# A change to a kernel

A Trainium2 kernel in Tile for eight cores. Each change is traced through the code before it is run; then its result is given, and at the end why.

## The inputs

From the reference program:

~~~python
D_MODEL = 1024
BATCH = 1
SEQ = 256
DEPTH = 1
GRID_W = 64
CTX_LEN = 256
N_MOD = 6
EPS = 1e-6
HGRN_HEADS = 8
HGRN_DK = 128
HGRN_DV = 128
HGRN_W = HGRN_HEADS * HGRN_DK
HGRN_CHUNK = 64
ATT_HEADS = 8
ATT_KV_HEADS = 2
ATT_GROUPS = ATT_HEADS // ATT_KV_HEADS
HEAD_DIM = 128
ATT_W = ATT_HEADS * HEAD_DIM
KV_W = ATT_KV_HEADS * HEAD_DIM
ROPE_AXIS_DIM = HEAD_DIM // 2
ROPE_THETA = 10000.0
Q_BLOCK = 128
N_BRANCH = 2
N_EXPERTS = 32
TOP_K = 4
D_EXPERT = 1024
SWIGLU_LIMIT = 7.0
SWIGLU_ALPHA = 1.702
IN_SIZES = (HGRN_W, HGRN_W, HGRN_W, HGRN_W, HGRN_W, ATT_W, KV_W, KV_W, D_MODEL, D_MODEL)
IN_COLS = sum(IN_SIZES)
kernel_name = "hybrid_hgrn2_gqa_moe_dit_layer"
_drawn_inputs = setup_float32
def setup_float32(seed: int = 0) -> dict:
    key = jax.random.key(0)
    ks = jax.random.split(key, 24)
    f32 = jnp.float32
    D = D_MODEL
    def nrm(k, shape, scale):
        return jax.random.normal(k, shape, f32) * scale
    return {
        "x": nrm(ks[0], (BATCH, SEQ, D), 1.0),
        "c": nrm(ks[1], (BATCH, D), 1.0),
        "ctx": nrm(ks[2], (BATCH, CTX_LEN, D), 1.0),
        "c_ctx": nrm(ks[3], (D,), 1.0),
        "w_mod": nrm(ks[4], (DEPTH, D, N_MOD * D), 0.5 * D ** -0.5),
        "b_mod": nrm(ks[5], (DEPTH, N_MOD * D), 0.02),
        "norm_g": 1.0 + nrm(ks[6], (DEPTH, 4, D), 0.05),
        "w_in": nrm(ks[7], (DEPTH, D, IN_COLS), D ** -0.5),
        "hgrn_lb": nrm(ks[8], (2, DEPTH + 1, HGRN_W), 0.1) + jnp.arange(DEPTH + 1, dtype=f32)[None, :, None],
        "hgrn_norm_g": 1.0 + nrm(ks[9], (DEPTH, HGRN_DV), 0.05),
        "qk_norm_g": 1.0 + nrm(ks[10], (DEPTH, 2, HEAD_DIM), 0.05),
        "w_branch": nrm(ks[11], (DEPTH, N_BRANCH, HGRN_W, D), HGRN_W ** -0.5),
        "w_out": nrm(ks[12], (DEPTH, D, D), D ** -0.5),
        "router_w": nrm(ks[13], (DEPTH, D, N_EXPERTS), D ** -0.5),
        "router_b": nrm(ks[14], (DEPTH, N_EXPERTS), 0.01),
        "w_up": nrm(ks[15], (DEPTH, N_EXPERTS, D, 2 * D_EXPERT), D ** -0.5),
        "b_up": nrm(ks[16], (DEPTH, N_EXPERTS, 2 * D_EXPERT), 0.02),
        "w_down": nrm(ks[17], (DEPTH, N_EXPERTS, D_EXPERT, D), D_EXPERT ** -0.5),
        "b_down": nrm(ks[18], (DEPTH, N_EXPERTS, D), 0.02),
    }
def setup_float32(seed=0):
    import zlib
    import numpy as np
    out = dict(_drawn_inputs(seed))
    spreads = {}
    factors = {'qk_norm_g': 4.889, 'router_b': 2.841, 'b_up': 8.0, 'b_down': 8.0}
    for name, (base, spread) in spreads.items():
        noise = np.random.default_rng([zlib.crc32(name.encode()), seed]).standard_normal(out[name].shape)
        drawn = base * np.exp(spread * noise) if base else spread * noise
        out[name] = __import__('jax').numpy.asarray(drawn.astype(out[name].dtype))
    for name, factor in factors.items():
        out[name] = (out[name] * factor).astype(out[name].dtype)
    return out
def setup_inputs():
    return {k: jnp.asarray(v).astype(jnp.bfloat16) for k, v in setup_float32(0).items()}
~~~

## The kernel

This version passes the check below. Parts that the changes do not touch are left out, as marked.

~~~python
from contextlib import ExitStack
import numpy as np
import ml_dtypes
from concourse import mybir, bass
A = mybir.ActivationFunctionType
O = mybir.AluOpType
AX = mybir.AxisListType
BF = mybir.dt.bfloat16
F32 = mybir.dt.float32
I32 = mybir.dt.int32
G8 = [list(range(8))]
ALL = ("core_a", "core_b", "hbm")
CAP = 96
def input_shard_spec():
    return {
        "hgrn_lb": (None, None, ALL),
        "w_branch": (None, None, None, ALL),
        "w_out": (None, ALL, None),
        "w_up": (None, ALL, None, None),
        "b_up": (None, ALL, None),
        "w_down": (None, ALL, None, None),
    }
def _consts():
    p = np.arange(128)
    ident = np.eye(128)
    iota = np.tile(np.arange(128), (128, 1))
    triu = (p[:, None] < p[None, :]).astype(np.float64)
    R = np.zeros((128, 128))
    for h in range(2):
        for i in range(32):
            R[h * 64 + i, h * 64 + 32 + i] = -1.0
            R[h * 64 + 32 + i, h * 64 + i] = 1.0
    bfc = np.concatenate([ident, iota, triu, R.T], axis=1).astype(ml_dtypes.bfloat16)
    inv = 10000.0 ** (-np.arange(0, 64, 2, dtype=np.float32) / 64.0)
    ang = np.zeros((128, 64), np.float32)
# ... lines 36 to 41 left out
    c = np.arange(32)
    same = (s[:, None] // 16) == (c[None, :] // 16)
    mF = same & (s[:, None] <= c[None, :])
    mB = same & (s[:, None] >= c[None, :])
    m = np.stack([mF, mF, mB, mB], axis=1).reshape(128, 128).astype(np.int32)
    return bfc, fc, m
def kernel(tc, ins, outs):
    nc = tc.nc
    V, S, PE, PO, SY = nc.vector, nc.scalar, nc.tensor, nc.gpsimd, nc.sync
# ... lines 51 to 57 left out
    class Pinned:
        def __init__(self, eng):
            self.eng = eng
        def __getattr__(self, name):
            f = getattr(self.eng, name)
            return lambda *a, **k: tc.keep_in_program_order(f(*a, **k))
    VP, SP_, PEP = Pinned(V), Pinned(S), Pinned(PE)
    chain = []
    pace = [3]
    def bulk(out_ap, in_ap, depth=None):
        d = SY.dma_start(out=out_ap, in_=in_ap)
        depth = depth or pace[0]
        if len(chain) >= depth:
            tc.add_manual_dep(
                d.ins, chain[-depth].ins.name,
                mybir.DependencyInfo(mybir.DependencyClass.Sync, mybir.DependencyReason.DATA),
                reason="pace",
            )
        chain.append(d)
        return d
    def bc(ap, shape):
        return ap.to_broadcast(shape)
    with tc.sbuf_pool(name="per", bufs=1, side="left") as per, tc.sbuf_pool(name="ew01", bufs=1, side="left") as ew01, ExitStack() as esL:
        unit = [None] * 8
        for i in range(5):
            unit[i] = ew01.tile([128, 8192], BF, name=f"un{i}")
        UP = [(0, 1), (3, 4), (6, 7), (1, 2)]
        DN = [2, 5, 0, 3]
        def wup(e, k, mt):
            t = unit[UP[e][k // 4]]
            return t[:, (k % 4) * 2048 + mt * 128 : (k % 4) * 2048 + (mt + 1) * 128]
        def wdn(e, j, h):
            return unit[DN[e]][:, j * 1024 + h * 512 : j * 1024 + (h + 1) * 512]
        def load_up(e):
            su = ins["w_up"][0, e].rearrange("(k p) n -> p k n", p=128)
            for k in range(8):
                t = unit[UP[e][k // 4]]
                for h in range(2):
                    bulk(t[:, (k % 4) * 2048 + h * 1024 : (k % 4) * 2048 + (h + 1) * 1024], su[:, k, h * 1024 : (h + 1) * 1024])
        def load_down(e):
            sd = ins["w_down"][0, e].rearrange("(k p) n -> p k n", p=128)
            for k in range(8):
                bulk(unit[DN[e]][:, k * 1024 : (k + 1) * 1024], sd[:, k, :])
        cb = per.tile([128, 512], BF, name="cb")
        ident, iota, triu, rotT = cb[:, 0:128], cb[:, 128:256], cb[:, 256:384], cb[:, 384:512]
        ones = per.tile([128, 128], BF, name="ones")
        V.memset(ones[:], 1.0)
        cst = per.tile([128, 2], F32, name="cst")
        V.memset(cst[:, 0:1], 1e-6)
        V.memset(cst[:, 1:2], 1.0)
        eps, one = cst[:, 0:1], cst[:, 1:2]
        pT = per.tile([128, 87], F32, name="pT")
        bupT = per.tile([128, 64], F32, name="bupT")
        mg1 = per.tile([128, 8], F32, name="mg1")
        sc2 = per.tile([128, 8], F32, name="sc2")
        sh2 = per.tile([128, 8], F32, name="sh2")
        mg5 = per.tile([128, 8], F32, name="mg5")
        rw = per.tile([128, 8, 32], BF, name="rw")
        rb = per.tile([1, 32], BF, name="rb")
        bdn = per.tile([32, 1024], BF, name="bdn")
        xTr = per.tile([128, 8, 32], BF, name="xTr")
        x1 = per.tile([128, 8, 32], F32, name="x1")
        bdT = per.tile([128, 256], BF, name="bdT")
        tok = per.tile([128, 2, 1024], BF, name="tok")
        cwl = per.tile([128, 8], F32, name="cwl")
        def rstd_of(pool, o_ap, ssq_ap, n, shape, nm, tag=None):
            l = pool.tile(shape, F32, name=nm, tag=tag or nm)
            S.activation(l[:], ssq_ap, A.Ln, scale=1.0 / n, bias=eps[0 : shape[0], :])
            S.activation(o_ap, l[:], A.Exp, scale=-0.5)
        with tc.sbuf_pool(name="mix", bufs=1, side="right") as mp, ExitStack() as es2, ExitStack() as es1, tc.psum_pool(name="ps", bufs=1) as pp:
            p2 = es2.enter_context(tc.sbuf_pool(name="p2", bufs=1, side="right"))
            p1 = es1.enter_context(tc.sbuf_pool(name="p1", bufs=1, side="right"))
            NB = {"h": 3, "a": 2, "c": 3}
            def bank(shape, dt=F32, name="bk", tag="c"):
                return pp.tile(shape, dt, name=name, tag=tag, bufs=NB[tag])
            wsrc = per.tile([128, 512], BF, name="wsrc")
            V.memset(wsrc[:], 0.0)
            def warm(n, tag="c", bk=None):
                t = (bk or bank)([128, 512], name="warm", tag=tag)
                for i in range(n):
                    PEP.matmul(t[:], wsrc[:, 0:128], wsrc[:], start=True, stop=True)
            cc2 = mp.tile([128, 2, 8], BF, name="cc2")
# ... lines 140 to 142 left out
            xr = [p1.tile([128, 1024], BF, name=f"xr{b}") for b in range(4)]
            wma = p1.tile([128, 8, 256], BF, name="wma")
# ... lines 145 to 149 left out
            prow = mp.tile([87, 128], BF, name="prow")
# ... lines 151 to 156 left out
            def load_w(nm, off, tile_=None, lo=0):
                t = tile_ if tile_ is not None else p2.tile([128, 8, 128], BF, name=nm)
                bulk(t[:, :, lo : lo + 128], wi3[:, :, bass.ds(off, 128)])
                return t
            wff = load_w("wff", 2048 + pid * 128)
            wfb = load_w("wfb", 3072 + pid * 128)
            wv = p2.tile([128, 8, 256], BF, name="wv")
# ... lines 164 to 167 left out
            wq = load_w("wq", pid * 128)
            wg = load_w("wg", 4096 + pid * 128)
            wgt = p2.tile([128, 8, 256], BF, name="wgt")
            load_w("wgt", 6656 + pid * 128, wgt, 0)
            load_w("wgt", 7680 + pid * 128, wgt, 128)
            fct = mp.tile([128, 128], F32, name="fct")
            S.dma_start(out=fct[:], in_=fc_d[:, :])
            msk = mp.tile([128, 128], I32, name="msk")
            S.dma_start(out=msk[:], in_=m_d[:, :])
            wmb = p2.tile([128, 8, 512], BF, name="wmb")
            for h in range(2):
                bulk(wmb[:, 4 * h : 4 * h + 4, :], wm[:, 4 * h : 4 * h + 4, bass.ds(2048 + pid * 512, 512)])
            wbr = mp.tile([128, 2, 8, 128], BF, name="wbr")
            for h in range(2):
                bulk(wbr[:, h], ins["w_branch"][0, h].rearrange("(k p) n -> p k n", p=128))
            wout = mp.tile([128, 1024], BF, name="wout")
            bulk(wout[:], ins["w_out"][0])
            xrow = mp.tile([32, 1024], BF, name="xrow")
# ... lines 186 to 188 left out
            brow = mp.tile([64, 128], BF, name="brow")
            PO.dma_start(out=brow[:], in_=ins["b_up"][0].rearrange("e (t p) -> (e t) p", p=128))
            PO.dma_start(out=bdn[:], in_=ins["b_down"][0])
            pace[0] = 4
            load_up(0)
            load_down(0)
            pace[0] = 3
            load_up(1)
            warm(9)
            cs = mp.tile([128, 2, 8], F32, name="cs")
            V.tensor_scalar_max(cs[:], cc2[:], -40.0)
# ... lines 200 to 202 left out
            sT = mp.tile([128, 8, 2], BF, name="sT")
            V.tensor_tensor(sT[:].rearrange("p k s -> p s k"), cs[:], cc2[:], O.mult)
            pm = bank([128, 2, 2])
            for j in range(2):
                for k in range(8):
                    PE.matmul(pm[:, j, :], wma[:, k, j * 128 : (j + 1) * 128], sT[:, k, :], start=k == 0, stop=k == 7)
            ma = mp.tile([128, 4], F32, name="ma")
            V.tensor_copy(ma[:], pm[:].rearrange("p j s -> p (j s)"))
            mA = mp.tile([128, 8, 4], F32, name="mA")
            with tc.collective(replica_groups=G8, shared_outs=[mA[:]], sems=1) as cc:
                (recv,) = cc.sems
                inc = cc.remote_dma_broadcast_einops(mA[:], ma[:], remote_sem=recv, repeat="R p f -> S p R f")
                cc.wait_inc(recv, inc, acquire=[mA[:]])
            warm(20)
            ssq = mp.tile([128, 4], F32, name="ssq")
            rs = mp.tile([128, 4], F32, name="rs")
            rl = mp.tile([128, 4], F32, name="rl")
            dhi = p1.tile([128, 4, 128], BF, name="dhi")
            dlo = p1.tile([128, 4, 128], BF, name="dlo")
            ssh = mp.tile([128, 2], F32, name="ssh")
            for b in range(4):
                jk = p1.tile([128, 1024], BF, name="jk", tag="jk", bufs=2)
# ... lines 225 to 234 left out
                S.activation(rs[:, c2], rl[:, c2], A.Exp, scale=-0.5)
                V.tensor_scalar_mul(dhi[:, b, :], ident, rs[:, c2])
                V.scalar_tensor_tensor(dlo[:, b, :], ident, rs[:, c2], dhi[:, b, :], O.mult, O.subtract)
            pps = bank([128, 87], BF, name="pps")
            PE.transpose(pps[:], prow[:], ident[0:87, 0:87])
            V.tensor_copy(pT[:], pps[:])
            bmT, ngT = pT[:, 0:48], pT[:, 48:80]
            mA16 = mA[:].rearrange("p r (j s) -> p (r j) s", s=2)
            sh0 = mp.tile([128, 8, 2], F32, name="sh0")
            sc0 = mp.tile([128, 8, 2], F32, name="sc0")
# ... lines 245 to 247 left out
            u = p2.tile([128, 8, 512], BF, name="u")
            uf = p1.tile([128, 8, 512], F32, name="uf")
            ul = p1.tile([128, 8, 512], BF, name="ul")
            for k in range(8):
                px = bank([128, 512], name="px", tag="hachacha"[k])
                for b in range(4):
                    PE.matmul(px[:, b * 128 : (b + 1) * 128], xr[b][:, k * 128 : (k + 1) * 128], dhi[:, b, :], start=True, stop=False)
                    PE.matmul(px[:, b * 128 : (b + 1) * 128], xr[b][:, k * 128 : (k + 1) * 128], dlo[:, b, :], start=False, stop=True)
                for s_, c_ in ((1, slice(0, 256)), (0, slice(256, 512))):
                    if k % 2 == 0:
# ... lines 258 to 264 left out
            g2T = mp.tile([128, 2], F32, name="g2T")
            lbr = pT[:, 80:84].rearrange("p (d l) -> p d l", l=2)
            dlt = mp.tile([128, 2], F32, name="dlt")
# ... lines 268 to 278 left out
            vtok = mp.tile([128, 4, 256], BF, name="vtok")
            pvs = []
            def vproj(b2):
                pv = bank([128, 2, 256], name="pv")
                pvs.append(pv)
                for bb in range(2):
                    b = 2 * b2 + bb
                    for k in range(8):
                        PEP.matmul(pv[:, bb, :], u[:, k, b * 128 : (b + 1) * 128], wv[:, k, :], start=k == 0, stop=k == 7)
# ... lines 288 to 299 left out
            gk = p3.tile([128, 2, 512], F32, name="gk")
            kk_ = p3.tile([128, 2, 512], BF, name="kk")
            SB = 260
            cumL = p3.tile([128, 660], F32, name="cumL")
            cumC = p3.tile([128, 660], F32, name="cumC")
            onesf = p3.tile([128, 256], F32, name="onesf")
# ... lines 306 to 309 left out
            ge = [p3.tile([128, 512], F32, name=f"ge{d}") for d in range(2)]
            gl = [p3.tile([128, 512], F32, name=f"gl{d}") for d in range(2)]
            QE16 = p3.tile([128, 2, 256], BF, name="QE16")
            KE16 = p3.tile([128, 2, 256], BF, name="KE16")
            PO.memset(QE16[:], 0.0)
            PO.memset(KE16[:], 0.0)
            sel = p3.tile([128, 2, 2, 32], F32, name="sel")
            PO.memset(sel[:], 0.0)
            rotf = p3.tile([128, 128], F32, name="rotf")
            PO.tensor_copy(rotf[:], rotT)
            cosT = p3.tile([128, 4, 64], F32, name="cosT")
            sinT = p3.tile([128, 4, 64], F32, name="sinT")
# ... lines 322 to 339 left out
            qT = mp.tile([128, 256], BF, name="qT")
# ... lines 341 to 346 left out
            def expo(h, eng):
                W = 2 * h
                nb = 256 // W
                ref = cumL[:, h - 1 : h - 1 + 2 * (SB + 1)].rearrange("p (d x) -> p d x", d=2)[:, :, 0:256].rearrange("p d (n w) -> p d n w", w=W)[:, :, :, 0:1]
                D = p3.tile([128, 2, nb, W], F32, name=f"D{h}", tag="D", bufs=3)
                eng.tensor_tensor(D[:], latv.rearrange("p d (n w) -> p d n w", w=W), bc(ref, [128, 2, nb, W]), O.subtract)
                Dt[h] = D
            expo(64, PO)
            expo(32, PO)
            nr = p3.tile([128, 2], F32, name="nr")
            VP.tensor_scalar_mul(nr[:, 0:1], cumL[:, 127:128], -1.0)
            VP.tensor_scalar_mul(nr[:, 1:2], cumL[:, SB + 128 : SB + 129], -1.0)
            dC = p3.tile([128, 2, 256], BF, name="dC")
            SP_.activation(dC[:, 0, :], cumC[:, 0:256], A.Exp, scale=-1.0, bias=cumC[:, 255:256])
            SP_.activation(dC[:, 1, :], cumC[:, SB : SB + 256], A.Exp)
            kd = p3.tile([128, 2, 256], BF, name="kd")
            qk2 = p3.tile([128, 768], BF, name="qk2")
            qg = p3.tile([128, 768], F32, name="qg")
# ... lines 365 to 381 left out
            E128 = p3.tile([128, 2, 256], BF, name="E128", tag="E", bufs=3)
# ... lines 383 to 386 left out
            kdT = p3.tile([128, 4, 128], BF, name="kdT")
# ... lines 388 to 392 left out
            rqk = p3.tile([128, 768], F32, name="rqk")
# ... lines 394 to 398 left out
            rs_ = p3.tile([128, 2, 256], F32, name="rs_")
# ... lines 400 to 404 left out
            for j in range(2):
                for k in range(8):
                    PEP.matmul(pg[:, j, :], wgt[:, k, j * 128 : (j + 1) * 128], u[:, k, 256:512], start=k == 0, stop=k == 7)
            SP_.activation(vtok[:, 2:4, :], pvs[1][:], A.Copy)
            dL = p3.tile([128, 2, 256], BF, name="dL")
            qd = p3.tile([128, 2, 256], BF, name="qd")
            def levels(h):
                E_ = p3.tile([128, 2, 256 // (2 * h), 2 * h], BF, name=f"E{h}", tag="E", bufs=3)
                D = Dt[h]
                SP_.activation(E_[:, :, :, h:], D[:, :, :, h:], A.Exp)
                SP_.activation(E_[:, :, :, 0:h], D[:, :, :, 0:h], A.Exp, scale=-1.0)
                return E_
            def sig_a(e, in_ap):
                SP_.activation(e, in_ap, A.Exp, scale=-1.0)
            def sig_b(o_ap, e):
                SP_.activation(e, e, A.Ln, bias=one)
                SP_.activation(o_ap, e, A.Exp, scale=-1.0)
            att = bank([128, 2, 256], name="att", tag="h")
            QE, KE = {}, {}
            def prods(h, Ef):
                QE[h] = p3.tile([128, 2, 256], BF, name=f"QE{h}", tag="QE", bufs=2)
                KE[h] = p3.tile([128, 2, 256], BF, name=f"KE{h}", tag="KE", bufs=2)
                VP.tensor_tensor(QE[h][:], Ef, qb2, O.mult)
                VP.tensor_tensor(KE[h][:], Ef, kl, O.mult)
            def cross(h):
                W = 2 * h
                for n in range(256 // W):
                    base = n * W
                    b, p0 = base // 128, base % 128
                    PEP.matmul(att[p0 : p0 + h, b, base + h : base + W], KE[h][:, 0, base : base + h], QE[h][:, 0, base + h : base + W], start=True, stop=True)
                    PEP.matmul(att[p0 + h : p0 + W, b, base : base + h], KE[h][:, 1, base + h : base + W], QE[h][:, 1, base : base + h], start=True, stop=True, tile_position=(0, p0 + h))
# ... lines 436 to 443 left out
                psc = bank([128, 512], name="psc", tag="a")
                pscs.append(psc)
                PEP.matmul(psc[:], qg[:, 512 + tb * 128 : 512 + (tb + 1) * 128], qg[:, 0:512], start=True, stop=True)
            pgr = bank([128, 256], name="pgr")
            for k in range(8):
                PEP.matmul(pgr[:], wg[:, k, :], u[:, k, 256:512], start=k == 0, stop=k == 7)
            prods(64, E64[:].rearrange("p d n w -> p d (n w)"))
            cross(64)
            E32 = levels(32)
# ... lines 453 to 455 left out
            prods(32, E32[:].rearrange("p d n w -> p d (n w)"))
            cross(32)
            E16 = levels(16)
            pmb = bank([128, 4], name="pmb")
            for j in range(4):
                for k in range(8):
                    PEP.matmul(pmb[:, j : j + 1], wmb[:, k, j * 128 : (j + 1) * 128], sT[:, k, 0:1], start=k == 0, stop=k == 7)
            mb = mp.tile([128, 4], F32, name="mb")
            mB = mp.tile([128, 8, 4], F32, name="mB")
            with tc.collective(replica_groups=G8, shared_outs=[mB[:]], sems=1) as cc:
                (recv,) = cc.sems
                SP_.activation(mb[:], pmb[:], A.Copy)
                inc = cc.remote_dma_broadcast_einops(mB[:], mb[:], remote_sem=recv, repeat="R p f -> S p R f")
                cc.wait_inc(recv, inc, acquire=[mB[:]])
            paT = p3.tile([128, 4, 256], BF, name="paT")
            mx = [p3.tile([128, 1], F32, name=f"mx{tb}") for tb in range(2)]
            sm = [p3.tile([128, 1], F32, name=f"sm{tb}") for tb in range(2)]
            pr = [p3.tile([128, 512], BF, name=f"pr{tb}") for tb in range(2)]
            def softmax(tb):
                VP.reduce_max(mx[tb][:], pscs[tb][:], axis=AX.X)
                VP.tensor_scalar_mul(mx[tb][:], mx[tb][:], -(128.0**-0.5))
                SP_.activation(pr[tb][:], pscs[tb][:], A.Exp, scale=128.0**-0.5, bias=mx[tb][:], accum_out=sm[tb][:])
            def softmax2(tb):
                VP.reciprocal(sm[tb][:], sm[tb][:])
                VP.tensor_scalar_mul(pr[tb][:], pr[tb][:], sm[tb][:])
                ptp = bank([128, 4, 128], BF, name="ptp")
                for sb in range(4):
                    PEP.transpose(ptp[:, sb, :], pr[tb][:, sb * 128 : (sb + 1) * 128], ident)
                return ptp
            softmax(0)
            Ep = p3.tile([128, 2, 256], BF, name="Ep")
            En = p3.tile([128, 2, 256], BF, name="En")
# ... lines 488 to 491 left out
                ks = slice(0, 16) if d == 0 else slice(16, 32)
                VP.tensor_tensor(QE16[:, d, :].rearrange("p (n w) -> p n w", w=32)[:, :, qs], E16[:, d, :, qs], qT[:].rearrange("p (n w) -> p n w", w=32)[:, :, qs], O.mult)
                VP.tensor_tensor(KE16[:, d, :].rearrange("p (n w) -> p n w", w=32)[:, :, ks], E16[:, d, :, ks], kl[:, d, :].rearrange("p (n w) -> p n w", w=32)[:, :, ks], O.mult)
            softmax(1)
            SP_.activation(En[:], Dv, A.Exp, scale=-1.0)
            ptp = softmax2(0)
            VP.tensor_scalar_min(eg, eg, 2.0**60)
            VP.tensor_copy(paT[:, :, 0:128], ptp[:])
            sge = gl[0][:, 0:256]
            sig_a(sge, pgr[:])
            ptp = softmax2(1)
            VP.tensor_scalar_min(sge, sge, 2.0**60)
            VP.tensor_copy(paT[:, :, 128:256], ptp[:])
            gs = p3.tile([128, 256], F32, name="gs")
            sig_b(gs[:], sge)
# ... lines 507 to 509 left out
            oaT = mp.tile([128, 256], BF, name="oaT")
            SP_.activation(oaT[:], poa[:], A.Copy)
            SP_.activation(dL[:, 0, :], cumL[:, 0:256], A.Exp)
            SP_.activation(dL[:, 1, :], cumL[:, SB : SB + 256], A.Exp, scale=-1.0, bias=cumL[:, SB + 256 : SB + 257])
# ... lines 514 to 518 left out
            QEd = p3.tile([128, 2, 256], BF, name="QEd")
            KEd = p3.tile([128, 2, 256], BF, name="KEd")
# ... lines 521 to 528 left out
                    base = n * 32
                    b, p0 = base // 128, base % 128
                    PEP.matmul(dia[p0 : p0 + 32, d, b, :], KEd[:, d, base : base + 32], QEd[:, d, base : base + 32], start=True, stop=True, tile_position=(0, p0))
            warm(3)
            Sst = p3.tile([128, 2, 128], BF, name="Sst")
            SP_.activation(Sst[:], Sp[:], A.Copy)
            attT = p3.tile([128, 2, 256], BF, name="attT")
            SP_.activation(attT[:], att[:], A.Copy)
            VP.copy_predicated(sel[:].rearrange("p d b c -> p (d b c)"), msk[:], dia[:].rearrange("p d b c -> p (d b c)"))
            s2 = p3.tile([128, 2, 32], F32, name="s2")
            VP.tensor_tensor(s2[:], sel[:, 0], sel[:, 1], O.add)
            for b in range(2):
# ... lines 541 to 544 left out
            po = bank([128, 256], name="po", tag="h")
            for d in range(2):
                PEP.matmul(po[:], Sst[:, d, :], qd[:, d, :], start=d == 0, stop=False)
            for b in range(2):
                PEP.matmul(po[:], vtok[:, 2 + b, 0:128], attT[:, b, :], start=False, stop=b == 1)
            VP.scalar_tensor_tensor(gs[:], gs[:], pT[:, 84:85], pgr[:], O.mult, O.mult)
            warm(2)
            osq = p3.tile([128, 256], BF, name="osq")
            SP_.activation(osq[:], po[:], A.Square)
            pso = bank([128, 256], name="pso", tag="h")
            PEP.matmul(pso[:], ones[:], osq[:], start=True, stop=True)
            VP.tensor_tensor(gs[:], gs[:], po[:], O.mult)
            ro = p3.tile([128, 256], F32, name="ro")
# ... lines 558 to 560 left out
            ohT = mp.tile([128, 256], BF, name="ohT")
            VP.tensor_tensor(ohT[:], gs[:], ro[:], O.mult)
            sgo = mp.tile([128, 2, 256], BF, name="sgo")
# ... lines 564 to 567 left out
            oag = p4.tile([128, 8, 256], BF, name="oag")
            ohg = p4.tile([128, 8, 256], BF, name="ohg")
            with tc.collective(replica_groups=G8, shared_outs=[oag[:], ohg[:]], sems=2) as cc:
                for g_, oT, sem in ((oag, oaT, cc.sems[0]), (ohg, ohT, cc.sems[1])):
                    inc = cc.remote_dma_broadcast_einops(g_[:], oT[:], remote_sem=sem, repeat="R p f -> S p R f")
                    cc.wait_inc(sem, inc, acquire=[g_[:]])
            def branch(bi, g_, nm, tag):
                py_ = bank([128, 256], name=nm, tag=tag)
                for h in range(8):
                    PE.matmul(py_[:], wbr[:, bi, h, :], g_[:, h, :], start=h == 0, stop=h == 7)
                return py_
            pya = branch(1, oag, "pya", "a")
            warm(6)
            ya = p4.tile([128, 256], BF, name="ya")
            V.tensor_tensor(ya[:], pya[:], sgo[:, 1, :], O.mult)
            pyh = branch(0, ohg, "pyh", "h")
            yb = p4.tile([128, 256], BF, name="yb")
            V.tensor_tensor(yb[:], pyh[:], sgo[:, 0, :], O.mult)
            V.tensor_tensor(yb[:], yb[:], ya[:], O.add)
            snd = p4.tile([128, 8, 8, 32], BF, name="snd")
            for m2 in range(4):
# ... lines 589 to 594 left out
                if m2 % 2 == 0:
                    S.activation(o_ap, i_ap, A.Copy)
                else:
                    V.tensor_copy(o_ap, i_ap)
            warm(7)
            rcv = p4.tile([128, 8, 256], BF, name="rcv")
            with tc.collective(replica_groups=G8, shared_outs=[rcv[:]], sems=1) as cc:
                (recv,) = cc.sems
                inc = cc.remote_dma_broadcast_einops(rcv[:], snd[:].rearrange("p s m j -> p s (m j)"), remote_sem=recv, rearrange="R P S F -> S P R F")
                cc.wait_inc(recv, inc, acquire=[rcv[:]])
            ew23 = esL.enter_context(tc.sbuf_pool(name="ew23", bufs=1, side="left", reuse_waits="tile"))
            for i in range(5, 8):
                unit[i] = ew23.tile([128, 8192], BF, name=f"un{i}")
            load_down(1)
            load_up(2)
            pxt = bank([128, 8, 32], BF, name="pxt")
            for k in range(8):
                PE.transpose(pxt[:, k, :], xrow[:, k * 128 : (k + 1) * 128], ident[0:32, 0:32])
            V.tensor_copy(xTr[:], pxt[:])
            pbu = bank([128, 64], BF, name="pbu")
            PE.transpose(pbu[:], brow[:], ident[0:64, 0:64])
            V.tensor_copy(bupT[:], pbu[:])
            mBf = p4.tile([128, 32], F32, name="mBf")
            V.tensor_tensor(mBf[:], mB[:].rearrange("p r j -> p (r j)"), bmT[:, 16:48], O.add)
            V.tensor_tensor(mg1[:], mBf[:, 0:8], ngT[:, 8:16], O.mult)
            V.tensor_copy(sh2[:], mBf[:, 8:16])
            V.scalar_tensor_tensor(sc2[:], mBf[:, 16:24], 1.0, ngT[:, 16:24], O.add, O.mult)
            V.tensor_tensor(mg5[:], mBf[:, 24:32], ngT[:, 24:32], O.mult)
            pz_t = bank([128, 256], name="pz", tag="a")
            for r in range(8):
                PE.matmul(pz_t[:], ident, rcv[:, r, :], start=r == 0, stop=r == 7)
            pz = pz_t[:].rearrange("p (m t) -> p m t", t=32)
            def row_rstd(pool, src, nm, pspool=None):
                sq = pool.tile([128, 8, 32], BF, name=nm + "q")
                S.activation(sq[:], src, A.Square)
                pz_ = bank([128, 32], name="psr")
                for m in range(8):
                    PE.matmul(pz_[:], ones[:], sq[:, m, :], start=m == 0, stop=m == 7)
                r_ = pool.tile([128, 32], F32, name=nm + "r")
                rstd_of(pool, r_[:], pz_[:], 1024.0, [128, 32], nm + "l")
                return bc(r_[:].unsqueeze(1), [128, 8, 32])
            def colb(t):
                return bc(t[:].unsqueeze(2), [128, 8, 32])
            warm(3)
            r1 = row_rstd(p4, pz, "z1")
            t1 = p4.tile([128, 8, 32], F32, name="t1")
            V.tensor_tensor(t1[:], pz, colb(mg1), O.mult)
            V.tensor_tensor(t1[:], t1[:], r1, O.mult)
            V.tensor_tensor(x1[:], t1[:], xTr[:], O.add)
            warm(4)
            r2 = row_rstd(p4, x1[:], "z2")
            tT = p4.tile([128, 8, 32], F32, name="tT")
            V.tensor_tensor(tT[:], x1[:], colb(sc2), O.mult)
            V.tensor_tensor(tT[:], tT[:], r2, O.mult)
            V.tensor_tensor(tT[:], tT[:], colb(sh2), O.add)
            tb16 = p4.tile([128, 8, 32], BF, name="tb16")
            V.tensor_copy(tb16[:], tT[:])
            tlo = p4.tile([128, 8, 32], BF, name="tlo")
            V.tensor_tensor(tlo[:], tT[:], tb16[:], O.subtract)
            plg = bank([16, 2, 32], name="plg", tag="h")
            for b in range(2):
                for q in range(2):
                    for k in range(8):
                        PEP.matmul(plg[:, b, :], (tb16, tlo)[q][:, k, b::2], rw[:, k, :], start=q == 0 and k == 0, stop=False)
                PE.matmul(plg[:, b, :], ones[0:1, 0:16], rb[:], start=False, stop=True)
            tro = p4.tile([16, 2, 1024], BF, name="tro")
            for b in range(2):
                ptr = bank([16, 1024], BF, name="ptr")
                for k in range(8):
                    PEP.transpose(ptr[:, k * 128 : (k + 1) * 128], tb16[:, k, b::2], ident)
                if b == 0:
                    S.activation(tro[:, b, :], ptr[:], A.Copy)
                else:
                    V.tensor_copy(tro[:, b, :], ptr[:])
            warm(6)
            lg = p4.tile([16, 2, 32], F32, name="lg")
            V.tensor_copy(lg[:], plg[:])
            m8 = p4.tile([16, 2, 8], F32, name="m8")
            for b in range(2):
                V.max(m8[:, b, :], lg[:, b, :])
            ex = p4.tile([16, 2, 32], F32, name="ex")
            V.tensor_tensor(ex[:], lg[:], bc(m8[:, :, 0:1], [16, 2, 32]), O.subtract)
            S.activation(ex[:], ex[:], A.Exp)
            mk = p4.tile([16, 2, 32], F32, name="mk")
            V.tensor_tensor(mk[:], lg[:], bc(m8[:, :, 3:4], [16, 2, 32]), O.is_ge)
            V.tensor_tensor(ex[:], ex[:], mk[:], O.mult)
            sme = p4.tile([16, 2], F32, name="sme")
            V.reduce_sum(sme[:], ex[:], axis=AX.X)
            V.reciprocal(sme[:], sme[:])
            cws = p4.tile([16, 8, 2, 4], F32, name="cws")
            V.tensor_tensor(cws[:].rearrange("p s b e -> p b s e"), ex[:].rearrange("p b (s e) -> p b s e", e=4), bc(sme[:].unsqueeze(2).unsqueeze(3), [16, 2, 8, 4]), O.mult)
            with tc.collective(replica_groups=G8, shared_outs=[tok[:], cwl[:]], sems=2) as cc:
                inc0 = cc.remote_dma_broadcast_einops(tok[:], tro[:], remote_sem=cc.sems[0], repeat="R p b f -> S (R p) b f")
                inc1 = cc.remote_dma_broadcast_einops(cwl[:], cws[:].rearrange("p s b e -> p s (b e)"), remote_sem=cc.sems[1], rearrange="R p S f -> S (R p) f")
                cc.wait_inc(cc.sems[1], inc1, acquire=[cwl[:]])
                cc.wait_inc(cc.sems[0], inc0, acquire=[tok[:]])
            cwb = p4.tile([16, 2, 32], BF, name="cwb")
            V.tensor_copy(cwb[:].rearrange("p b (s e) -> p s b e", e=4), cws[:])
            pcw = bank([32, 2, 16], BF, name="pcw")
            for b in range(2):
                PE.transpose(pcw[:, b, :], cwb[:, b, :], ident[0:16, 0:16])
            cwT = p4.tile([32, 16, 2], BF, name="cwT")
            V.tensor_copy(cwT[:].rearrange("e p b -> e b p"), pcw[:])
            pbd = bank([128, 8, 32], name="pbd")
            for m in range(8):
                PE.matmul(pbd[:, m, :], bdn[:, m * 128 : (m + 1) * 128], cwT[:].rearrange("e p b -> e (p b)"), start=True, stop=True)
            warm(6)
            V.tensor_copy(bdT[:], pbd[:].rearrange("p m t -> p (m t)"))
            sgd = mp.tile([16, 1], F32, name="sgd")
            SP_.activation(sgd[:], sme[:, 0:1], A.Sigmoid)
        with tc.sbuf_pool(name="moe", bufs=2, side="right", reuse_waits="tile") as mo, tc.psum_pool(name="ps2", bufs=1) as p2:
            def bank(shape, dt=F32, name="bk"):
                return p2.tile(shape, dt, name=name, tag="b", bufs=4)
            def warm2(n):
                t = bank([128, 512], name="warm")
                for i in range(n):
                    PEP.matmul(t[:], wsrc[:, 0:128], wsrc[:], start=True, stop=True)
            mko = mo.tile([128, 8], BF, name="mko", bufs=1)
            V.tensor_scalar(mko[:], cwl[:], 0.0, None, O.is_gt)
            cwlb = mo.tile([128, 8], BF, name="cwlb", bufs=1)
            V.tensor_copy(cwlb[:], cwl[:])
            pps = bank([128, 8], name="ppos")
            PE.matmul(pps[:, 0:4], triu, mko[:, 0:4], start=True, stop=True)
            PE.matmul(pps[:, 4:8], triu, mko[:, 4:8], start=True, stop=False)
            PE.matmul(pps[:, 4:8], ones[:], mko[:, 0:4], start=False, stop=True)
            pos = mo.tile([128, 8], F32, name="pos", bufs=1)
            V.tensor_scalar(pos[:], mko[:], -1000.0, 1000.0, O.mult, O.add)
            V.tensor_tensor(pos[:], pos[:], pps[:], O.add)
            fps = [p2.tile([128, 2, 256], F32, name=f"f{i}") for i in range(4)]
            oh, scT, wsl, xg = [], [], [], []
            for e in range(4):
                o1 = mo.tile([128, 2, CAP], BF, name=f"oh{e}", bufs=1)
                for b in range(2):
                    V.tensor_scalar(o1[:, b, :], iota[:, 0:CAP], pos[:, b * 4 + e : b * 4 + e + 1], None, O.is_equal)
                oh.append(o1)
            for e in range(4):
                pace[0] = 5
                if e == 1:
                    load_down(2)
                    load_up(3)
                if e == 2:
                    load_down(3)
                g1 = mo.tile([128, 8, CAP], BF, name="xg", bufs=2)
                for h in range(2):
                    pgt = bank([128, 4, CAP], name="pgt")
                    for m in range(4):
                        for b in range(2):
                            PE.matmul(pgt[:, m, :], tok[:, b, (4 * h + m) * 128 : (4 * h + m + 1) * 128], oh[e][:, b, :], start=b == 0, stop=b == 1)
                    if h == 0:
                        S.activation(g1[:, 0:4, :], pgt[:], A.Copy)
                    else:
                        V.tensor_copy(g1[:, 4:8, :], pgt[:])
                pws = bank([CAP, 1], name="pws")
                for b in range(2):
                    PE.matmul(pws[:], oh[e][:, b, :], cwlb[:, b * 4 + e : b * 4 + e + 1], start=b == 0, stop=b == 1)
                w1 = mo.tile([CAP, 1], F32, name="w1")
                V.tensor_copy(w1[:], pws[:])
                pst = bank([CAP, 2, 128], BF, name="pst")
                for b in range(2):
                    PE.transpose(pst[:, b, :], oh[e][:, b, :], ident)
                sc = mo.tile([CAP, 256], BF, name="sc")
                V.tensor_copy(sc[:], pst[:].rearrange("p b t -> p (b t)"))
                act = mo.tile([128, 8, CAP], BF, name="act")
                for hh in range(2):
                    pgl = bank([128, 4, CAP], name="pgl")
                    pln = bank([128, 4, CAP], name="pln")
                    for pt, off in ((pgl, 0), (pln, 8)):
                        for j in range(4):
                            mt = off + 4 * hh + j
                            for k in range(8):
                                PE.matmul(pt[:, j, :], wup(e, k, mt), g1[:, k, :], start=k == 0, stop=k == 7)
                    gl = mo.tile([128, 4, CAP], BF, name="gl")
                    ln = mo.tile([128, 4, CAP], BF, name="ln")
                    sg = mo.tile([128, 4, CAP], BF, name="sg")
# ... lines 769 to 776 left out
                ysb = mo.tile([CAP, 1024], BF, name="ysb")
# ... lines 778 to 788 left out
            fs = mo.tile([128, 8, 8, 32], BF, name="fs", bufs=1)
            fr = mo.tile([128, 8, 256], BF, name="fr", bufs=1)
# ... lines 791 to 798 left out
            with tc.collective(replica_groups=G8, shared_outs=[fr[:]], sems=1) as cc:
                (recv,) = cc.sems
                inc = cc.remote_dma_broadcast_einops(fr[:], fs[:].rearrange("p s m j -> p s (m j)"), remote_sem=recv, rearrange="R P S F -> S P R F")
                cc.wait_inc(recv, inc, acquire=[fr[:]])
            warm2(9)
            pf_ = bank([128, 8, 32], name="pfin")
# ... lines 805 to 810 left out
            t3 = mo.tile([128, 8, 32], F32, name="t3", bufs=1)
            V.tensor_tensor(t3[:], pf_[:], colb(mg5), O.mult)
            V.tensor_tensor(t3[:], t3[:], r3, O.mult)
            xo = mo.tile([128, 8, 32], BF, name="xo", bufs=1)
            V.tensor_tensor(xo[:], t3[:], x1[:], O.add)
            oro = mo.tile([16, 2, 1024], BF, name="oro", bufs=1)
# ... lines 817 to 824 left out
            orr = mo.tile([128, 2, 1024], BF, name="orr", bufs=1)
            with tc.collective(replica_groups=G8, shared_outs=[orr[:]], sems=1) as cc:
                (recv,) = cc.sems
                inc = cc.remote_dma_broadcast_einops(orr[:], oro[:], remote_sem=recv, repeat="R p b f -> S (R p) b f")
                cc.wait_inc(recv, inc, acquire=[orr[:]])
            SY.dma_start(out=out.rearrange("(q b) f -> q b f", b=2), in_=orr[:])
~~~

## The check

Each version is built for the chip and then run in the instruction-level simulator with its race detector on. The run must end, and the outputs must be finite and agree with the reference within bounds. A version can fail by a data race, a semaphore race, a deadlock, NaN or inf, wrong values, a read of memory that it has not written, or a refusal by the build. The simulator fills memory that was never written with NaN and refuses most reads of bytes that still belong to an earlier tile. Tile gives a tile its slot at its first write; tiles of one tag take their slots in the order in which the code first writes them, while other ready work may be reordered; a deadlock over slots is found when the kernel is built.

## Change 1, to the kernel above

~~~diff
--- before.py
+++ after.py
@@ -88,9 +88,11 @@
             return t[:, (k % 4) * 2048 + mt * 128 : (k % 4) * 2048 + (mt + 1) * 128]
         def wdn(e, j, h):
             return unit[DN[e]][:, j * 1024 + h * 512 : j * 1024 + (h + 1) * 512]
-        def load_up(e):
+        def load_up(e, d2=None):
             su = ins["w_up"][0, e].rearrange("(k p) n -> p k n", p=128)
             for k in range(8):
+                if d2 and k == 4:
+                    pace[0] = d2
                 t = unit[UP[e][k // 4]]
                 for h in range(2):
                     bulk(t[:, (k % 4) * 2048 + h * 1024 : (k % 4) * 2048 + (h + 1) * 1024], su[:, k, h * 1024 : (h + 1) * 1024])
@@ -193,7 +195,7 @@
             load_up(0)
             load_down(0)
             pace[0] = 3
-            load_up(1)
+            load_up(1, 2)
             warm(9)
             cs = mp.tile([128, 2, 8], F32, name="cs")
             V.tensor_scalar_max(cs[:], cc2[:], -40.0)
@@ -456,17 +458,7 @@
             prods(32, E32[:].rearrange("p d n w -> p d (n w)"))
             cross(32)
             E16 = levels(16)
-            pmb = bank([128, 4], name="pmb")
-            for j in range(4):
-                for k in range(8):
-                    PEP.matmul(pmb[:, j : j + 1], wmb[:, k, j * 128 : (j + 1) * 128], sT[:, k, 0:1], start=k == 0, stop=k == 7)
-            mb = mp.tile([128, 4], F32, name="mb")
-            mB = mp.tile([128, 8, 4], F32, name="mB")
-            with tc.collective(replica_groups=G8, shared_outs=[mB[:]], sems=1) as cc:
-                (recv,) = cc.sems
-                SP_.activation(mb[:], pmb[:], A.Copy)
-                inc = cc.remote_dma_broadcast_einops(mB[:], mb[:], remote_sem=recv, repeat="R p f -> S p R f")
-                cc.wait_inc(recv, inc, acquire=[mB[:]])
+            warm(5)
             paT = p3.tile([128, 4, 256], BF, name="paT")
             mx = [p3.tile([128, 1], F32, name=f"mx{tb}") for tb in range(2)]
             sm = [p3.tile([128, 1], F32, name=f"sm{tb}") for tb in range(2)]
@@ -495,11 +487,13 @@
             softmax(1)
             SP_.activation(En[:], Dv, A.Exp, scale=-1.0)
             ptp = softmax2(0)
+            warm(4)
             VP.tensor_scalar_min(eg, eg, 2.0**60)
             VP.tensor_copy(paT[:, :, 0:128], ptp[:])
             sge = gl[0][:, 0:256]
             sig_a(sge, pgr[:])
             ptp = softmax2(1)
+            warm(3)
             VP.tensor_scalar_min(sge, sge, 2.0**60)
             VP.tensor_copy(paT[:, :, 128:256], ptp[:])
             gs = p3.tile([128, 256], F32, name="gs")
@@ -529,7 +523,7 @@
                     base = n * 32
                     b, p0 = base // 128, base % 128
                     PEP.matmul(dia[p0 : p0 + 32, d, b, :], KEd[:, d, base : base + 32], QEd[:, d, base : base + 32], start=True, stop=True, tile_position=(0, p0))
-            warm(3)
+            warm(4)
             Sst = p3.tile([128, 2, 128], BF, name="Sst")
             SP_.activation(Sst[:], Sp[:], A.Copy)
             attT = p3.tile([128, 2, 256], BF, name="attT")
@@ -545,12 +539,13 @@
             po = bank([128, 256], name="po", tag="h")
             for d in range(2):
                 PEP.matmul(po[:], Sst[:, d, :], qd[:, d, :], start=d == 0, stop=False)
+            warm(4)
             for b in range(2):
                 PEP.matmul(po[:], vtok[:, 2 + b, 0:128], attT[:, b, :], start=False, stop=b == 1)
             VP.scalar_tensor_tensor(gs[:], gs[:], pT[:, 84:85], pgr[:], O.mult, O.mult)
-            warm(2)
             osq = p3.tile([128, 256], BF, name="osq")
             SP_.activation(osq[:], po[:], A.Square)
+            warm(3)
             pso = bank([128, 256], name="pso", tag="h")
             PEP.matmul(pso[:], ones[:], osq[:], start=True, stop=True)
             VP.tensor_tensor(gs[:], gs[:], po[:], O.mult)
@@ -574,13 +569,25 @@
             def branch(bi, g_, nm, tag):
                 py_ = bank([128, 256], name=nm, tag=tag)
                 for h in range(8):
-                    PE.matmul(py_[:], wbr[:, bi, h, :], g_[:, h, :], start=h == 0, stop=h == 7)
+                    PEP.matmul(py_[:], wbr[:, bi, h, :], g_[:, h, :], start=h == 0, stop=h == 7)
                 return py_
             pya = branch(1, oag, "pya", "a")
-            warm(6)
+            pmb = bank([128, 4], name="pmb")
+            for j in range(4):
+                for k in range(8):
+                    PEP.matmul(pmb[:, j : j + 1], wmb[:, k, j * 128 : (j + 1) * 128], sT[:, k, 0:1], start=k == 0, stop=k == 7)
+            mb = mp.tile([128, 4], F32, name="mb")
+            mB = mp.tile([128, 8, 4], F32, name="mB")
+            with tc.collective(replica_groups=G8, shared_outs=[mB[:]], sems=1) as cc:
+                (recv,) = cc.sems
+                SP_.activation(mb[:], pmb[:], A.Copy)
+                inc = cc.remote_dma_broadcast_einops(mB[:], mb[:], remote_sem=recv, repeat="R p f -> S p R f")
+                cc.wait_inc(recv, inc, acquire=[mB[:]])
+            warm(7)
             ya = p4.tile([128, 256], BF, name="ya")
             V.tensor_tensor(ya[:], pya[:], sgo[:, 1, :], O.mult)
             pyh = branch(0, ohg, "pyh", "h")
+            warm(2)
             yb = p4.tile([128, 256], BF, name="yb")
             V.tensor_tensor(yb[:], pyh[:], sgo[:, 0, :], O.mult)
             V.tensor_tensor(yb[:], yb[:], ya[:], O.add)
@@ -596,7 +603,7 @@
                     S.activation(o_ap, i_ap, A.Copy)
                 else:
                     V.tensor_copy(o_ap, i_ap)
-            warm(7)
+            warm(11)
             rcv = p4.tile([128, 8, 256], BF, name="rcv")
             with tc.collective(replica_groups=G8, shared_outs=[rcv[:]], sems=1) as cc:
                 (recv,) = cc.sems
@@ -622,27 +629,28 @@
             V.tensor_tensor(mg5[:], mBf[:, 24:32], ngT[:, 24:32], O.mult)
             pz_t = bank([128, 256], name="pz", tag="a")
             for r in range(8):
-                PE.matmul(pz_t[:], ident, rcv[:, r, :], start=r == 0, stop=r == 7)
+                PEP.matmul(pz_t[:], ident, rcv[:, r, :], start=r == 0, stop=r == 7)
             pz = pz_t[:].rearrange("p (m t) -> p m t", t=32)
             def row_rstd(pool, src, nm, pspool=None):
                 sq = pool.tile([128, 8, 32], BF, name=nm + "q")
                 S.activation(sq[:], src, A.Square)
                 pz_ = bank([128, 32], name="psr")
                 for m in range(8):
-                    PE.matmul(pz_[:], ones[:], sq[:, m, :], start=m == 0, stop=m == 7)
+                    PEP.matmul(pz_[:], ones[:], sq[:, m, :], start=m == 0, stop=m == 7)
                 r_ = pool.tile([128, 32], F32, name=nm + "r")
                 rstd_of(pool, r_[:], pz_[:], 1024.0, [128, 32], nm + "l")
                 return bc(r_[:].unsqueeze(1), [128, 8, 32])
             def colb(t):
                 return bc(t[:].unsqueeze(2), [128, 8, 32])
-            warm(3)
+            warm(1)
             r1 = row_rstd(p4, pz, "z1")
             t1 = p4.tile([128, 8, 32], F32, name="t1")
             V.tensor_tensor(t1[:], pz, colb(mg1), O.mult)
             V.tensor_tensor(t1[:], t1[:], r1, O.mult)
             V.tensor_tensor(x1[:], t1[:], xTr[:], O.add)
-            warm(4)
+            warm(5)
             r2 = row_rstd(p4, x1[:], "z2")
+            warm(6)
             tT = p4.tile([128, 8, 32], F32, name="tT")
             V.tensor_tensor(tT[:], x1[:], colb(sc2), O.mult)
             V.tensor_tensor(tT[:], tT[:], r2, O.mult)
@@ -698,7 +706,7 @@
             pbd = bank([128, 8, 32], name="pbd")
             for m in range(8):
                 PE.matmul(pbd[:, m, :], bdn[:, m * 128 : (m + 1) * 128], cwT[:].rearrange("e p b -> e (p b)"), start=True, stop=True)
-            warm(6)
+            warm(7)
             V.tensor_copy(bdT[:], pbd[:].rearrange("p m t -> p (m t)"))
             sgd = mp.tile([16, 1], F32, name="sgd")
             SP_.activation(sgd[:], sme[:, 0:1], A.Sigmoid)
~~~

### Trace

1. The diff, hunk by hunk.
- `load_up(e, d2=None)` sets `pace[0] = d2` at k == 4. `load_up(1, 2)` uses it, touching DMA pacing only.
- The `pmb` block (a tag "c" bank, `mb`, `mB`, one collective with one semaphore) leaves the spot after `levels(16)`. `warm(5)` replaces it.
- `warm(4)` and `warm(3)` are added after the two `softmax2` calls (tag "c").
- `warm(3)` becomes 4 after `dia`. A `warm(4)` enters the open `po` group. `warm(2)` before `osq` becomes `warm(3)` after the Square.
- `branch` matmuls become pinned. The `pmb` block lands after `branch(1, ...)`, followed by `warm(7)`, and `warm(2)` follows `pyh`.
- Later warm counts change. The `pz_t` and `row_rstd` matmuls become pinned.

2. Pacing. The first `load_up(1)` trips, k = 0..3, are paced at 3, and k = 4..7 at 2, so each waits on `chain[-2]`. Does the 2 persist? Yes: `load_down(1)` and `load_up(2)` run at 2 until `pace[0] = 5` in the expert loop. Each edge points at an older DMA already in `chain`, so no cycle forms. Bytes and destinations are unchanged.

3. Does `load_up(1)` still fill the right units? `UP[1] = (3, 4)`: k = 0 writes `unit[3]` columns 0..2047, k = 4 writes `unit[4]` columns 0..2047, k = 7 writes 6144..8191. Same as before; the test on `d2` alters no index.

4. The PSUM budget. `NB = {"h": 3, "a": 2, "c": 3}` is 8 banks and stays so. A warm tile is [128, 512] fp32 = 2048 B, one bank.

5. Can the new warms deadlock over tag "c"? `pgr` keeps one bank until the `gs` multiply reads it. The printed order around it is now warm(5), ptp0, warm(4), ptp1, warm(3). Take the harshest case, one bank left for these. `warm(5)` has no reader, so its bank frees after its own matmuls. ptp0 is written by four transposes. `warm(4)` needs ptp0's release, which is `VP.tensor_copy(paT[:, :, 0:128], ptp[:])`. Before it on the vector queue stand `softmax2(0)`'s two operations and the min on `eg`, none of which reads a matmul issued after `warm(4)`. So the copy runs, then `warm(4)`, then ptp1.

6. The second trip: ptp1 is freed by the copy into `paT[:, :, 128:256]`. That sits behind the min on `sge`, which comes from `sig_a(sge, pgr[:])`, and `pgr` was complete long before. `warm(3)` follows. No wait points forward. The tags of banks allocated on the left-out lines are not visible.

7. `warm(4)` inside the `po` group. Is the accumulation disturbed? `po` has tag "h", the warm tile tag "c", so the banks differ. The Trainium skill's PSUM page says a starting matmul clears written-bits over the 2 KiB bank it targets, on the quadrants it writes. `po`'s bits survive, and the later `start=False` matmuls add.

8. The moved `warm(3)` after the Square: does it block `pso`? `pso` takes tag "h" and depends on `osq`; the warm matmuls read only `wsrc`, which `V.memset(wsrc[:], 0.0)` wrote. All warm reads are covered by that line.

9. Pinned `branch`. On TensorE the order is now 8 matmuls on `oag`, 32 for `pmb`, 7 warm, 8 on `ohg`, 2 warm. `oag` is acquired by `cc.wait_inc(sem, inc, acquire=[g_[:]])`. None of these feeds the sends of `oaT` or `ohT`, so no core withholds its own send on account of the pinning.

10. The moved collective. `mB` is a fresh `mp` tile [128, 8, 4] F32; each core sends `mb` [128, 4] with its own `recv`. The wait on `mB` leaves its old place and now stands before `mBf`, its only printed reader: `V.tensor_tensor(mBf[:], mB[:]..., bmT[:, 16:48], O.add)`. That comes after the block, and `acquire=[mB[:]]` orders it. All eight cores see the collectives in the same new order: oag/ohg, mB, rcv.

11. Operands of the moved `pmb` matmuls. `sT` belongs to `mp`, which lasts through the block. `wmb` belongs to `p2`, entered on `es2`. Are its bytes still its own after `p4` exists? The lines that open `p4` and might close `es2` (564 to 567) are left out.

12. What sizes say about that. Per partition: `per` about 11.8 KB, `ew01` 81920 B, `ew23` 49152 B, `mp` about 14.9 KB, `p4` about 27.5 KB, and `p2` at least 32768 B of printed tiles. Together about 218,000 B against about 208 KiB, so an early close of `p2` is likely.

13. Which `p4` tiles would lie over `wmb`? If tiles stack in order, `wmb` starts behind `wff`, `wfb`, `wv`, `wq`, `wg`, `wgt`: at least 16384 B in, ending at 24576 B; two more 2048 B weights on the left-out lines would shift it to 20480..28672. In `p4`, `oag`, `ohg`, `ya`, `yb`, `snd` take bytes 0..13311 and `rcv` 13312..17407. Smaller tiles, `t1` and `tT`, come above, and so does `tro`.

14. Is `wmb` overwritten before `pmb` reads it? The tiles from `mBf` on depend on `mB`, hence on `pmb`. If `p4` starts where `p2` did, `rcv` could touch the lowest kilobyte only under the smaller offset. A release that counted every later accessor for the whole of `p2` would instead hold back `oag` and make a cycle with the pinned `branch`. Which rule applies is not printed, so this remains a risk.

15. The later pinning. `pz_t` (tag "a") waits for `rcv`; `psr` (tag "c") is freed by the Ln. For `z2`, eight pinned matmuls follow `warm(5)`, and `warm(6)` follows them; their input `sq` comes from `x1`, not from a later TensorE instruction. No cycle. The last change, `warm(7)` after `pbd`, takes another "c" bank; `pcw` and `ptr` have readers that do not depend on it.

16. Weighing. No printed line produces a race, a wrong value or a slot cycle. The riskiest new access is the late read of `wmb`: its load precedes it, and the tiles expected over it are mostly written after `mB`, through the `acquire=[mB[:]]` wait. The pool close behind it is unseen and keeps the forecast cautious; a pass is slightly likelier, and a slot deadlock is the main alternative.

Verdict before the run: it passes the check (chance of passing: 56 in 100).

### Result

The version deadlocked.

~~~text
concourse.bass_interp.DeadlockException: Deadlock detected!
Core 0, ins I-887, BassTilePoolBoundary (release boundary of pool p2) from kernel.py::561 deadlocked waiting for instruction I-935, InstMatmult from kernel.py::63 to complete in instruction I-887
Core 0, ins I-887, BassTilePoolBoundary (release boundary of pool p2) from kernel.py::561 deadlocked waiting for instruction I-910, InstMatmult from kernel.py::63 to complete in instruction I-887
Core 0, ins I-887, BassTilePoolBoundary (release boundary of pool p2) from kernels/kernel.
~~~

## Trying a fix

Step 14 found this cycle: the `p2` boundary I-887 waits for pinned matmuls I-910 and I-935, likely `pmb` reads of `wmb`; the third entry is cut. `wmb` needs a pool that outlives them: `mp`, which keeps the later block and pinning.

~~~diff
--- before.py
+++ after.py
@@ -177,5 +177,5 @@
             msk = mp.tile([128, 128], I32, name="msk")
             S.dma_start(out=msk[:], in_=m_d[:, :])
-            wmb = p2.tile([128, 8, 512], BF, name="wmb")
+            wmb = mp.tile([128, 8, 512], BF, name="wmb")
             for h in range(2):
                 bulk(wmb[:, 4 * h : 4 * h + 4, :], wm[:, 4 * h : 4 * h + 4, bass.ds(2048 + pid * 512, 512)])
~~~

With `wmb` in `mp`, no printed `p2` tile is read after `oag`, so the boundary no longer waits for TensorE work behind `branch`. Before the close the space total is unchanged, as 8192 B only change pools. Afterwards step 12's sum without `p2` is about 185,000 B, so about 193,500 B stays below about 208 KiB. A bank wait on left-out lines, hidden so far, is the main remaining risk. Chance of passing: 86 in 100.

The patched version passed the check.

The passing run confirms that moving `wmb` alone ends the cycle; the patched version was not run on a chip. The patch cures the fault for the check and keeps the whole change: late `pmb`, late `mB` exchange, pinned `branch`. It gives up 8192 B, held until `mp` closes. The run does not prove the estimated space total. The late block's other operand, `sT`, was already in `mp`, so no further place needs mending.

## Why change 1 failed

The rule that decides the case comes from the message and the code: this pool's release boundary waits for all accessors of its tiles, even ones written later in the program. In change 1 the boundary waits for the `pmb` matmuls that read `wmb`; these are pinned behind the `oag` matmuls of `branch`, which wait for the exchange into `oag`; and `oag` lies in `p4`, whose space waits for the boundary. The lines that close `p2` and open `p4` are left out, so this last link is inferred. In the passing kernel the `pmb` matmuls stood after `E16 = levels(16)`, before the `oag` exchange, and `branch` used unpinned `PE.matmul`, so nothing that the boundary waited for depended on `oag`.

On a chip. The build stops while the instructions are being ordered, so no program exists and nothing reaches a chip.

The trace in hindsight. Step 14 reached the mechanism, then set it aside with "Which rule applies is not printed". It tested byte overlap between `wmb` and `rcv` instead, assuming a release by tile or bytes.

The printed code argued against that. `ew23` and `moe` ask for `reuse_waits="tile"`, which suggests a whole-pool wait by default; whether the pool of `oag` asks for it too stands on a line left out. Step 12's sum had already made an early close likely.

Step 9 is false: "None of these feeds the sends of `oaT` or `ohT`" overlooks that the `pmb` matmuls feed the release which the receive into `oag` needs. Step 16's forecast is wrong too: it held a pass to be likelier, and the alternative it named was a slot deadlock, while the message reports a pool boundary. Step 14 also errs, as to data, in "The tiles from `mBf` on depend on `mB`": the `z1` tiles of `row_rstd` are computed from `pz`, hence from `rcv`, and not from `mB`; the pinned order puts them after the `pmb` matmuls. The recounted sizes in steps 12 and 13 hold. The patched version passed, so the run showed no second fault.

To carry over. When a read is moved later, check whether it passes the point where its tile's pool closes, and whether program-order pinning or a data dependency puts it behind work that needs the pool opened in that space.
